# A change to a kernel

A Trainium2 kernel in raw Bass. Each change is traced through the code before it is run; then its result is given, and at the end why.

## The inputs

From the reference program:

~~~python
D_MODEL = 1024
BATCH = 1
SEQ = 256
DEPTH = 1
N_META = 16
CHUNK = 128
PAD_FRONT = CHUNK - N_META
D_MIX = D_MODEL
RET_HEADS = 4
RET_DK = D_MIX // 2 // RET_HEADS
RET_DV = D_MIX // 2 // RET_HEADS
MLSTM_HEADS = 4
MLSTM_DH = D_MIX // 2 // MLSTM_HEADS
CONV_K = 5
N_EXPERTS = 16
EC_CAPACITY = 2
D_FF = 128 * ((8 * D_MODEL // 3 + 127) // 128)
ROPE_BASE = 10000.0
EPS = 1e-6
NEG = -1e30
RET_QK = RET_HEADS * RET_DK
RET_V = RET_HEADS * RET_DV
ML_W = MLSTM_HEADS * MLSTM_DH
N_GATES = 4 * MLSTM_HEADS
PROJ_SIZES = (RET_QK, RET_QK, RET_V, RET_V, ML_W, ML_W, ML_W, ML_W, N_GATES)
PROJ_COLS = sum(PROJ_SIZES)
SPLIT_AT = tuple(int(s) for s in np.cumsum(PROJ_SIZES)[:-1])
DEPTH_2 = 2
N_EVEN = (DEPTH_2 + 1) // 2
N_ODD = DEPTH_2 // 2
NEG_INF = -1e30
Q_BLOCK = 128
FOX_WIDTH = D_MODEL // 2
FOX_HEAD_DIM = 64
FOX_HEADS = FOX_WIDTH // FOX_HEAD_DIM
SC_WIDTH = D_MODEL - FOX_WIDTH
SC_GROUPS = SC_WIDTH // 64
SC_K = 3
LRU_WIDTH = D_MODEL
LRU_BW = 256
RG_CONV_K = 4
def setup_inputs(seed=0):
    out = dict(first_inputs(seed))
    for name, value in second_inputs(seed + 1).items():
        if name != "x":
            out[name + "_2"] = value
    return out
def setup_inputs(seed=0):
    import zlib
    import numpy as np
    out = dict(_drawn_inputs(seed))
    spreads = {}
    factors = {'conv_b': 4.062,
     'g_mix_post_2': 2.719,
     'g_cross_pre_2': 3.533,
     'g_cross_post_2': 3.046,
     'g_ffn_pre_2': 2.792,
     'g_ffn_post_2': 4.259,
     'c_conv_b_2': 4.679,
     'c_b_a_2': 60.135,
     'c_b_i_2': 23.503}
    for name, (base, spread) in spreads.items():
        noise = np.random.default_rng([zlib.crc32(name.encode()), seed]).standard_normal(out[name].shape)
        drawn = base * np.exp(spread * noise) if base else spread * noise
        out[name] = jnp.asarray(drawn.astype(out[name].dtype))
    for name, factor in factors.items():
        out[name] = (out[name] * factor).astype(out[name].dtype)
    return out
~~~

## The kernel

This version passes the check below. Parts that the changes do not touch are left out, as marked.

~~~python
from contextlib import ExitStack
import numpy as np
import concourse.bass as bass
from concourse import mybir
P = 128
F32 = mybir.dt.float32
F32R = mybir.dt.float32r
U32 = mybir.dt.uint32
ALU = mybir.AluOpType
ACT = mybir.ActivationFunctionType
AX = mybir.AxisListType
D = 1024
KT = D // P
SEQ = 256
META = 16
T = META + SEQ
TT = (T + P - 1) // P
ROWS = [min(P, T - P * i) for i in range(TT)]
H = 4
# ... lines 20 to 27 left out
SLOTS = 11
SLOT = KT * 256
# ... lines 30 to 52 left out
def constants():
# ... lines 54 to 62 left out
    half = 64
# ... lines 64 to 67 left out
    rot = np.zeros((P, P), f)
# ... lines 69 to 91 left out
def build(nc, t, out, upto=99):
    with ExitStack() as ctx:
# ... lines 94 to 99 left out
        def S(name):
            if name not in sems:
                sems[name] = ctx.enter_context(nc.semaphore(name))
            return sems[name]
        bank = [ctx.enter_context(nc.psum_tensor(f"bank{i}", [P, 512], F32)) for i in range(8)]
        W = sb("weight_ring", SLOTS * SLOT)
# ... lines 106 to 108 left out
        SQ = sb("squares", KT * T)
# ... lines 110 to 118 left out
        def vec(name, i):
            tile, at, n = VEC_AT[name]
            return VC[:, tile * P + at + i:tile * P + at + i + 1]
# ... lines 122 to 128 left out
        def tiles(ap, n):
            return ap.rearrange("p (t n) -> p t n", t=n)
# ... lines 131 to 138 left out
        smax = small[:, 96:104]
# ... lines 140 to 146 left out
        uT = z(KT * T)
        QKP = z(8 * (T + 2 * PAD))
        NUM = QKP[:, 0:8 * T]
        QK = z(8 * T)
        mvT, moT, rqT, rkT, rvT, rgT = (z(H * T) for _ in range(6))
# ... lines 152 to 158 left out
        rot = z(P)
# ... lines 160 to 166 left out
        ret_rstd = QK[:, H * T:2 * H * T]
        HM = mvT
        RET = rvT
# ... lines 170 to 182 left out
        u2 = uT
# ... lines 184 to 188 left out
        ys = SQ[:, 0:512]
        Se = SQ[:, 512:512 + T]
# ... lines 191 to 200 left out
        fox_e = [cz(512), cz(512)]
        fox_nm = SQ[:, 0:512]
        fox_pt = [cz(512), cz(512)]
        fox_bar = SQ[:, 1280:1792]
        frow, frow2, frow3 = SQ[:, 512:768], SQ[:, 768:1024], SQ[:, 1024:1280]
# ... lines 206 to 220 left out
        A_CHUNKS = [("w_in", c) for c in (8, 9, 10, 11, 12, 13, 0, 1, 2, 3, 4, 5, 14, 15, 6, 7)]
        A_CHUNKS += [("w_out", c) for c in range(4)]
        NA = len(A_CHUNKS)
        C_CHUNKS = []
        for L in range(2):
            if L == 0:
                C_CHUNKS += [("ab", c) for c in range(12)]
# ... lines 228 to 235 left out
        A_USES = [len([k for k in range(NA) if k % SLOTS == s]) for s in range(SLOTS)]
        B_USES = [3 * EXP if s < ESLOTS else 0 for s in range(SLOTS)]
        def landed(s):
            return S(f"ring_landed{s}")
        class Projections:
            def __init__(self):
                self.entries = []
                self.taken = {"act": 0, "dve": 0}
                self.last = {}
            def add(self, bank_no, taker):
                before = self.last.get(bank_no)
                self.entries.append((bank_no, taker, before))
                self.taken[taker] += 1
                self.last[bank_no] = (taker, self.taken[taker])
# ... lines 250 to 256 stand in the diff
                if L == 0:
                    for k in range(12):
                        C["ab", k] = pj.add(k % 4, "act")
                    for k in range(4):
                        C["mix_out", 0, k] = pj.add(k % 4, "act")
                else:
                    for k in range(5):
                        C["c_in", k] = pj.add(k % 4, "act")
                    for k in range(8):
                        C["c_gates", k] = pj.add(k % 4, "act")
                    for k in range(5, 8):
                        C["c_in", k] = pj.add(k % 4, "act")
                    for k in range(4):
                        C["mix_out", 1, k] = pj.add(k % 4, "act")
                for k in range(4):
                    C["xq", L, k] = pj.add(k % 4, "act")
                for k in range(4):
                    C["xo", L, k] = pj.add(k % 4, "act")
                for k in range(FT // 2):
                    C["gate", L, k] = pj.add((2 * k) % 4, "dve")
                    C["up", L, k] = pj.add((2 * k + 1) % 4, "dve")
                for k in range(4):
                    C["down", L, k] = pj.add(k, "act")
        chunk_used = []
        for name, c in C_CHUNKS:
            L = int(name[-1]) if name[-1].isdigit() else None
            if name == "ab":
                entry = C["ab", c]
            elif name in ("ab_out", "c_out"):
                entry = C["mix_out", 0 if name == "ab_out" else 1, c]
            elif name == "c_in":
                entry = C["c_in", (c + 4) % 8]
            elif name in ("c_a", "c_i"):
                entry = C["c_gates", 3 if name == "c_a" else 7]
# ... lines 291 to 293 left out
            elif name[:-1] == "down":
                entry = C["down", L, 3]
            else:
                entry = C[name[:-1], L, c]
            chunk_used.append((S("proj_ready"), entry + 1))
        c_index = {key: k for k, key in enumerate(C_CHUNKS)}
# ... lines 300 to 303 left out
        def raw_slot(k):
            return W[:, (k % CSLOTS) * SLOT:(k % CSLOTS + 1) * SLOT]
        highs = rounded("weights_high_ring", "weight_ring", CSLOTS * SLOT, PSLOTS * SLOT)
        lows = rounded("weights_low_ring", "weight_ring", (CSLOTS + PSLOTS) * SLOT, PSLOTS * SLOT)
        x_high = rounded("input_high", "weight_ring", (CSLOTS + 2 * PSLOTS) * SLOT, SLOT)
        x_low = rounded("input_low", "squares", 0, SLOT)
        def part(ring, n):
            return ring[:, (n % PSLOTS) * SLOT:(n % PSLOTS + 1) * SLOT]
        def chunk_landed(eng, key):
            k = c_index[key]
# ... lines 314 to 316 left out
        def taken_after(who, k):
            return sum(1 for e in pj.entries[:k + 1] if e[1] == who)
        def pe_bank_free(pe, k):
            before = pj.entries[k][2]
            if before:
                pe.wait_ge(S(f"proj_taken_{before[0]}"), before[1])
        def proj_ready(eng, k):
            eng.wait_ge(S("proj_ready"), k + 1)
# ... lines 325 to 329 left out
        def _(sp):
# ... lines 331 to 348 left out
            for k, (name, c) in enumerate(A_CHUNKS):
                if k >= SLOTS:
                    sp.wait_ge(S("proj_ready"), 2 * (k - SLOTS + 1))
                src = w_in if name == "w_in" else w_out
                sp.dma_start(tiles(W[:, (k % SLOTS) * SLOT:(k % SLOTS + 1) * SLOT], KT),
                             src[:, :, 256 * c:256 * c + 256]).then_inc(landed(k % SLOTS), 16)
# ... lines 355 to 390 left out
            for s in range(ESLOTS):
                sp.wait_ge(S("proj_ready"), 2 * last_a_use(s))
                gate_load(0, s)
            sp.wait_ge(S("proj_ready"), 2 * NA)
# ... lines 395 to 446 left out
        def _(pool):
# ... lines 448 to 451 left out
            for name, dst in (("cos", cosT), ("sin", sinT), ("rot", rot)):
                pool.dma_start(dst, t[name]).then_inc(S("rotary_landed"), 16)
# ... lines 454 to 469 left out
            pool.wait_ge(S("proj_ready"), 2 * NA)
# ... lines 471 to 496 left out
        def _(pe):
            norms = [0]
            def norm_part(q, width):
                pe.wait_ge(S("norm_squares"), 4 * norms[0] + q + 1)
                sq = tiles(SQ[:, 0:KT * width], KT)
                for i in (2 * q, 2 * q + 1):
                    last = pe.matmul(bank[7][:, 0:width], ones[:], sq[:, i, :], start=(i == 0), stop=(i == KT - 1))
                if q == 3:
                    last.then_inc(S("norm_sum"), 1)
                    norms[0] += 1
            def norm_sum(width):
                for q in range(4):
                    norm_part(q, width)
            def column_tile(k, slot, off, moving, width, at=0, kt=KT, wait=True, done=True, fresh=None):
                if wait:
                    pe_bank_free(pe, k)
                w = tiles(W[:, slot * SLOT:(slot + 1) * SLOT], kt)
                for i in range(kt):
                    if fresh is not None:
                        pe.wait_ge(S("norm_out"), fresh + i + 1)
                    last = pe.matmul(bank[pj.entries[k][0]][:, at:at + width], w[:, i, off:off + P], moving[:, i, :],
                                     start=(i == 0), stop=(i == kt - 1))
                if done:
                    last.then_inc(S("proj_ready"), 1)
                return last
            def chunk_a(k):
                pe.wait_ge(landed(k % SLOTS), 16 * (k // SLOTS + 1))
# ... lines 524 to 538 left out
            norm_sum(T)
            u3 = tiles(uT, KT)
# ... lines 541 to 543 left out
            for g in range(2):
                for i in range(KT):
                    last = pe.matmul(bank[4 + g][0:8, 0:T], gw[:, i, 8 * g:8 * g + 8], u3[:, i, :],
# ... lines 547 to 551 left out
            def project_tile(n):
                k = n // 2
                if n % 2 == 0:
                    chunk_a(k)
                column_tile(A_FIRST[n], k % SLOTS, P * (n % 2), u3, T)
            def project_a(first, last_chunk):
                for n in range(2 * first, 2 * last_chunk):
                    project_tile(n)
            project_a(0, 6)
# ... lines 561 to 563 left out
                    for h in range(H):
                        last = pe.transpose(bank[dst_bank + j][0:ROWS[j], P * h:P * h + P],
                                            s3[:, h, P * j:P * j + ROWS[j]], ident[:])
                    last.then_inc(S("values_ready"), 1)
# ... lines 568 to 585 stand in the diff
            last.then_inc(S("acol_ready"), 1)
            qk = tiles(QK, 8)
            mv3 = tiles(mv, TT)
            def scores(q, k, gate, sem):
# ... lines 590 to 593 left out
            def stab(n):
                h, d = n // 2, n % 2
                r = 4 * d + h
                if n == 0:
                    pe.wait_ge(S("rotary_taken"), 2 * H)
# ... lines 599 to 601 left out
                pe.matmul(bank[7][:, 0:T], pick[0:8, P * r:P * r + P], sf[0:8, :], start=True, stop=True)\
                    .then_inc(S("stab_bcast"), 1)
            def span(d, j):
                return (P * j, T) if d == 0 else (0, min(T, P * (j + 1)))
# ... lines 606 to 611 stand in the diff
                r = 4 * d + h
                if n + 1 < 8:
                    stab(n + 1)
                project_tile(24 + n)
                pt = tiles(SQ[:, (n % 2) * 816:(n % 2 + 1) * 816], TT)
# ... lines 617 to 644 left out
            def head_variance(sq, first_bank, n):
                sq3 = tiles(sq, H)
                pe.wait_ge(S("hn_squares"), n + 1)
                for h in range(H):
                    last = pe.matmul(bank[first_bank + h][:, 0:T], ones[:], sq3[:, h, :], start=True, stop=True)
                last.then_inc(S("hn_var"), 1)
            rq3, rk3, rv3 = tiles(rqT, H), tiles(rkT, H), tiles(rv, TT)
            pe.wait_ge(S("rot_out"), 8)
            pe.wait_ge(S("args_ready"), 8)
            for h in range(H):
                scores(rq3[:, h, :], rk3[:, h, :], (S("m_probs"), 8) if h == 0 else (S("r_probs"), h), "r_scores")
                if h == 0:
                    pe.wait_ge(S("hm_ready"), 1)
                    pe.wait_ge(S("proj_taken_act"), 32)
                    head_mean(HM, 0)
                if h == 2:
                    head_variance(hm_squares, 0, 0)
                pt = tiles(SQ[:, (h % 2) * 816:(h % 2 + 1) * 816], TT)
                pe.wait_ge(S("r_probs"), h + 1)
                if h:
                    pe.wait_ge(S("ret_taken"), h)
                for j in range(TT):
                    last = pe.matmul(bank[7][:, 0:T], rv3[0:ROWS[j], j, P * h:P * h + P], pt[0:ROWS[j], j, :],
                                     start=(j == 0), stop=(j == TT - 1))
# ... lines 669 to 683 stand in the diff
            u23 = tiles(u2, KT)
            for j in range(TT):
                for i in range(KT):
                    last = pe.matmul(bank[4][0:ROWS[j], 16 * j:16 * j + 16], u23[:, i, P * j:P * j + ROWS[j]], rw[:, i, :],
# ... lines 688 to 690 left out
            for n in range(2 * TT):
                j, half = n // 2, n % 2
                b = [0, 1, 2, 3, 5, 6][n]
                for i in range(4):
                    last = pe.transpose(bank[b][0:ROWS[j], P * i:P * i + P], u23[:, 4 * half + i, P * j:P * j + ROWS[j]], ident[:])
# ... lines 696 to 711 left out
            norm_sum(256)
# ... lines 713 to 726 left out
            def hidden(e, first_bank, sem, use):
                for s in range(ESLOTS):
# ... lines 729 to 731 left out
                    w = W[:, s * DFF:(s + 1) * DFF].rearrange("p (f j) -> p f j", j=FT)
                    for c, (lo, hi) in enumerate(HCHUNKS):
                        for half in range(2):
                            last = pe.matmul(bank[first_bank + c][MPAD * half:MPAD * half + MPAD, 0:(hi - lo) * HF],
                                             xs3[:, s, :], w[:, lo:hi, HF * half:HF * half + HF],
# ... lines 737 to 753 left out
            with pe.Fori(0, EXP) as e:
# ... lines 755 to 776 left out
                for j in range(FT):
# ... lines 778 to 783 left out
                    for half in range(2):
                        last = pe.matmul(bank[6][MPAD * half:MPAD * half + MPAD, :], hidT[:, at:at + MPAD],
                                         W[:, j * D + 512 * half:j * D + 512 * half + 512],
# ... lines 787 to 793 left out
            pe.wait_ge(S("scatter_taken"), 8 * (EXP + 1))
            norm_sum(256)
            hn3 = tiles(hN, KT)
            outs = [8 * 5]
# ... lines 798 to 810 stand in the diff
            def post_normed(pairs):
                for k, one in enumerate(pairs):
                    one()
                    if k:
                        norm_part(k - 1, 256)
                norm_part(3, 256)
                outs[0] += 8
            def transpose_probs(n, e2, src, pairs):
# ... lines 819 to 821 left out
                for qi in range(2):
                    for m in range(2):
                        last = pe.transpose(bank[7][:, 256 * m + P * qi:256 * m + P * qi + P],
                                            src[:, 256 * qi + P * m:256 * qi + P * m + P], ident[:])
                last.then_inc(S("pt_ready"), 1)
            def split_landed(key):
                k = c_index[key]
# ... lines 829 to 840 left out
            def pair3(key, entry):
                high, low = (tiles(w, KT) for w in split_landed(key))
                xh, xl = tiles(x_high, KT), tiles(x_low, KT)
                pe_bank_free(pe, entry)
                for half in range(2):
                    c = slice(P * half, P * half + P)
                    last = three_passes(bank[pj.entries[entry][0]][:, 256 * half:256 * half + 256],
                                        [((high[:, i, c], low[:, i, c]), (xh[:, i, :], xl[:, i, :])) for i in range(KT)],
                                        True, True)
                last.then_inc(S("proj_ready"), 1)
            att = [0]
            for L in range(2):
                pre_normed()
                if L == 0:
# ... lines 855 to 857 left out
                    for i in range(KT):
                        last = pe.matmul(bank[6][0:8, 0:256], fw[:, i, :], hn3[:, i, :], start=(i == 0), stop=(i == KT - 1))
                    last.then_inc(S("fox_logits"), 1)
                    for k in range(4):
                        pair(("ab", k), C["ab", k], hn3)
                    for k in (4, 5):
                        s = chunk_landed(pe, ("ab", k))
                        pe_bank_free(pe, C["ab", k])
                        w = tiles(W[:, s * SLOT:(s + 1) * SLOT], KT)
                        for m in range(2):
                            for i in range(KT):
                                last = pe.matmul(bank[k % 4][:, 256 * m:256 * m + 256], hn3[:, i, P * m:P * m + P], w[:, i, :],
                                                 start=(i == 0), stop=(i == KT - 1))
                        last.then_inc(S("proj_ready"), 1)
                    q3, k3, v3 = tiles(fq, 4), tiles(fk, 4), fv
                    def fox_scores(n):
# ... lines 874 to 876 left out
                        for qi in range(2):
                            pe.matmul(bank[5][:, 256 * qi:256 * qi + 256], q3[r:r + 64, n // 2, P * qi:P * qi + P],
# ... lines 879 to 881 left out
                    pe.wait_ge(S("proj_taken_act"), taken_after("act", C["ab", 5]))
                    pe.wait_ge(S("fox_row_ready"), 1)
                    pe.wait_ge(S("fox_tables"), 32)
                    fox_scores(0)
                    for n in range(8):
# ... lines 887 to 894 stand in the diff
                        r = 64 * (n % 2)
                        for m in range(2):
                            at = 512 * (n // 4) + 256 * m + 64 * (n % 4)
                            last = pe.matmul(bank[4][r:r + 64, 0:256], v3[:, at:at + 64], fox_pt[n % 2][:, 256 * m:256 * m + 256],
# ... lines 899 to 902 left out
                else:
                    for k in range(5):
                        pair(("c_in", (k + 4) % 8), C["c_in", k], hn3, k == 0)
                    lu3 = tiles(lu, KT)
                    pe.wait_ge(S("lru_conv"), KT)
                    for k in range(8):
# ... lines 909 to 911 left out
                        w = tiles(W[:, s * SLOT:(s + 1) * SLOT], KT)
                        b = k % 4
                        pe_bank_free(pe, C["c_gates", k])
                        for half in range(2):
                            for i in range(2):
                                last = pe.matmul(bank[k % 4][:, 256 * half:256 * half + 256], w[:, 2 * b + i, P * half:P * half + P],
                                                 lu3[:, 2 * b + i, :], start=(i == 0), stop=(i == 1))
                        last.then_inc(S("proj_ready"), 1)
                    for k in range(5, 8):
                        pair(("c_in", (k + 4) % 8), C["c_in", k], hn3)
                    pe.wait_ge(S("mixed"), 3)
                y3 = tiles(yT, KT)
                post_normed([lambda k=k: pair(("ab_out" if L == 0 else "c_out", k), C["mix_out", L, k], y3)
                             for k in range(4)])
                pre_normed()
                for k in range(4):
                    pair((f"xq{L}", k), C["xq", L, k], hn3, k == 0)
                xq3 = tiles(xq, KT)
# ... lines 930 to 939 stand in the diff
                n0 = 8 + 4 * L
                cross_scores(n0)
                for n in range(n0, n0 + 4):
                    h = n % 4
                    if n < n0 + 3:
# ... lines 945 to 947 left out
                    if n == n0:
# ... lines 949 to 959 left out
                post_normed([lambda k=k: pair((f"xo{L}", k), C["xo", L, k], xo3) for k in range(4)])
                pre_normed()
                pair((f"gate{L}", 0), C["gate", L, 0], hn3, True)
# ... lines 963 to 968 left out
                for b in range(4):
                    pe_bank_free(pe, C["down", L, b])
                for c in range(FT // 2):
                    high, low = (tiles(w, 2) for w in split_landed((f"down{L}", c)))
                    pe.wait_ge(S("hidden_split"), L * (FT // 2) + c + 1)
                    for i in range(KT):
# ... lines 975 to 978 left out
                        if c == FT // 2 - 1 and i % 2 == 1:
                            last.then_inc(S("proj_ready"), 1)
                    if c < FT // 2 - 1:
                        last.then_inc(S("ffn_down_used"), 1)
                norm_sum(256)
# ... lines 984 to 986 left out
            for n in range(4):
                j, half = n // 2, n % 2
                for i in range(4):
                    last = pe.transpose(bank[n][:, P * i:P * i + P], x3[:, 4 * half + i, P * j:P * j + P], ident[:])
                last.then_inc(S("out_ready"), 1)
        @block.scalar
        def _(act):
            steps = [0]
            def after(ins):
                steps[0] += 1
                ins.then_inc(S("act_step"), 1)
                act.wait_ge(S("act_step"), steps[0])
# ... lines 999 to 1001 left out
            def squares_pair(q, src, width):
                act.activation(tiles(SQ[:, 0:KT * width], KT)[:, 2 * q:2 * q + 2, :], src, ACT.Square)\
# ... lines 1004 to 1009 left out
            def rstd(width):
                n = norms[0]
                norms[0] += 1
                act.wait_ge(S("norm_sum"), n + 1)
# ... lines 1014 to 1024 left out
            ht3, u3 = tiles(hT[:], KT), tiles(uT, KT)
# ... lines 1026 to 1055 left out
            def take(k, dst, func=ACT.Copy, scale=1.0, src=None):
                proj_ready(act, k)
                b = bank[pj.entries[k][0]]
                act.activation(dst, b[:, 0:T] if src is None else src(b), func, scale=scale)\
                   .then_inc(S("proj_taken_act"), 1)
            def values(dst, first, count):
                d3 = tiles(dst, TT)
                for j in range(TT):
                    act.wait_ge(S("values_ready"), count + j + 1)
                    act.activation(d3[0:ROWS[j], j, :], bank[4 + j][0:ROWS[j], :], ACT.Copy).then_inc(S("values_taken"), 1)
# ... lines 1066 to 1106 left out
            act.wait_ge(S("proj_taken_act"), 32)
            act.activation(QK[:, 0:H * T], rgT, ACT.Tanh, scale=0.5).then_inc(S("rg_tanh"), 1)
# ... lines 1109 to 1112 left out
            def hn_rstd(dst, first_bank, n):
# ... lines 1114 to 1118 left out
                act.activation(dst, dst, ACT.Exp, scale=-0.5).then_inc(S("hn_rstd"), 1)
            ret3 = tiles(RET, H)
            for h in range(H):
                if h == 1:
                    hn_squares(HM, hm_squares, 0)
                if h == 3:
                    hn_rstd(hm_rstd, 0, 0)
                act.wait_ge(S("ret_ready"), h + 1)
                act.activation(ret3[:, h, :], bank[7][:, 0:T], ACT.Copy).then_inc(S("ret_taken"), 1)
            hn_squares(RET, SQ[:, 0:H * T], 1)
            hn_rstd(ret_rstd, 4, 1)
# ... lines 1130 to 1135 left out
            for j in range(TT):
                last = act.activation(a3[0:ROWS[j], j, :], bank[4][0:ROWS[j], 16 * j:16 * j + 16], ACT.Exp,
                                      bias=smax[0:ROWS[j], j:j + 1], accum_out=ssum[0:ROWS[j], j:j + 1])
                last.then_inc(S("router_exps"), 1)
            ut3 = tiles(utok, TT)
            for n in range(2 * TT):
                j, half = n // 2, n % 2
                act.wait_ge(S("utok_ready"), n + 1)
                act.activation(ut3[0:ROWS[j], j, 512 * half:512 * half + 512], bank[[0, 1, 2, 3, 5, 6][n]][0:ROWS[j], :], ACT.Copy)\
# ... lines 1145 to 1152 left out
            act.wait_ge(S("norm_sum"), 3)
# ... lines 1154 to 1176 left out
            x3, hn3, y3 = tiles(xT, KT), tiles(hN, KT), tiles(yT, KT)
# ... lines 1178 to 1186 left out
            def post_norm(entries):
                for n, k in enumerate(entries):
                    proj_ready(act, k)
                    b = bank[pj.entries[k][0]]
                    squares_pair(n, tiles(b[:], 2), 256)
                    act.activation(hN[:, 512 * n:512 * n + 512], b[:], ACT.Copy).then_inc(S("proj_taken_act"), 1)
                rstd(256)
                outs[0] += 8
# ... lines 1195 to 1201 stand in the diff
                    last.then_inc(S("att_exps"), 1)
            def take_probs(n, dst):
                act.wait_ge(S("pt_ready"), n + 1)
                act.activation(dst, bank[7][:], ACT.Copy).then_inc(S("pt_taken"), 1)
            for L in range(2):
                pre_norm()
                if L == 0:
                    act.wait_ge(S("magnitudes"), 4)
                    after(act.activation(frow2[0:8], frow2[0:8], ACT.Exp, scale=-1.0))
                    act.activation(frow2[0:8], frow2[0:8], ACT.Ln, bias=1.0).then_inc(S("log_terms"), 1)
                    for k in range(6):
                        dst = (fq, fk, fv)[k // 2]
# ... lines 1214 to 1225 stand in the diff
                            ins.then_inc(S("att_out_taken"), 1)
                    act.wait_ge(S("att_out_taken"), 4)
                else:
# ... lines 1229 to 1232 left out
                    def gelu_in(k):
                        entry = C["c_in", 4 + k]
                        proj_ready(act, entry)
                        b = bank[pj.entries[entry][0]]
                        act.activation(SQ[:, 512 * k:512 * k + 512], b[:], ACT.Square).then_inc(S("gelu_square"), 1)
                        act.activation(lgate[:, 512 * k:512 * k + 512], b[:], ACT.Copy).then_inc(S("proj_taken_act"), 1)
                    def gelu_tanh(k):
                        act.wait_ge(S("gelu_cubic"), k + 1)
                        v = SQ[:, 512 * k:512 * k + 512]
# ... lines 1242 to 1246 left out
                    for k in range(8):
                        dst, hb = (ta, half_a) if k < 4 else (ti, half_i)
                        b = k % 4
                        proj_ready(act, C["c_gates", k])
                        src = bank[pj.entries[C["c_gates", k]][0]]
                        act.activation(dst[:, 512 * b:512 * b + 256], src[:, 0:256], ACT.Tanh, bias=hb[:, 2 * b:2 * b + 1], scale=0.5)
                        act.activation(dst[:, 512 * b + 256:512 * b + 512], src[:, 256:512], ACT.Tanh,
                                       bias=hb[:, 2 * b + 1:2 * b + 2], scale=0.5).then_inc(S("proj_taken_act"), 1)
                        if k < 4:
                            act.wait_ge(S("proj_taken_act"), taken_after("act", C["c_gates", k]))
# ... lines 1257 to 1275 left out
                n0 = 8 + 4 * L
                att_softmax(n0, att_e[0], 1.0 / 16, True)
                for n in range(n0, n0 + 4):
                    if n < n0 + 3:
                        att_softmax(n + 1, att_e[(n + 1) % 2], 1.0 / 16, True)
                    take_probs(n, att_pt[n % 2])
# ... lines 1282 to 1285 left out
                for k in range(FT // 2):
                    n = L * (FT // 2) + k
                    proj_ready(act, C["gate", L, k])
                    if k >= 2:
                        act.wait_ge(S("hidden_split"), n - 1)
                    act.activation(fth[k % 2], bank[pj.entries[C["gate", L, k]][0]][:], ACT.Tanh, scale=0.5)\
# ... lines 1292 to 1294 left out
            for n in range(4):
                j, half = n // 2, n % 2
                act.wait_ge(S("out_ready"), n + 1)
                act.activation(tiles(yT, 2)[:, j, 512 * half:512 * half + 512], bank[n][:], ACT.Copy).then_inc(S("out_rows"), 1)
        @block.vector
        def _(dve):
            steps = [0]
            def after(ins):
                steps[0] += 1
                ins.then_inc(S("dve_step"), 1)
                dve.wait_ge(S("dve_step"), steps[0])
            norms = [0]
            def norm_apply(src3, gain, layer_at, dst3, width):
                n = norms[0]
                for i in range(KT):
                    last = dve.scalar_tensor_tensor(out=dst3[:, i, :], in0=src3[:, i, :], scalar=vec(gain, layer_at + i),
# ... lines 1311 to 1318 left out
            ht3, u3 = tiles(hT[:], KT), tiles(uT, KT)
# ... lines 1320 to 1368 left out
            for i in range(8):
                dve.wait_ge(S("proj_taken_act"), i + 1)
# ... lines 1371 to 1384 left out
            def unit_args(n):
                h, d = n // 2, n % 2
                r = 4 * d + h
                pt = tiles(SQ[:, (n % 2) * 816:(n % 2 + 1) * 816], TT)
# ... lines 1389 to 1402 left out
            def unit_probs(n):
                h, d = n // 2, n % 2
                pt = tiles(SQ[:, (n % 2) * 816:(n % 2 + 1) * 816], TT)
# ... lines 1406 to 1413 left out
            dve.wait_ge(S("rotary_landed"), 48)
            dve.wait_ge(S("qk_ready"), 8)
            for n in range(8):
                src = tiles(rqT if n < H else rkT, H)[:, n % H, :]
                tmp = SQ[:, (n % 2) * T:(n % 2 + 1) * T]
                dve.wait_ge(S("rotary_ready"), n + 1)
                dve.tensor_tensor(tmp, bank[7][:, 0:T], sinT, ALU.mult).then_inc(S("rotary_taken"), 1)
                after(dve.tensor_tensor(src, src, cosT, ALU.mult))
                dve.wait_ge(S("rotary_taken"), n + 1)
# ... lines 1423 to 1448 left out
            dve.wait_ge(S("proj_taken_act"), 28)
# ... lines 1450 to 1459 left out
            def head_apply(src, rstd, n, gain, out_tile):
                s3, rs = tiles(src, H), tiles(rstd, H)
                dve.wait_ge(S("hn_rstd"), n + 1)
                for h in range(H):
                    last = dve.scalar_tensor_tensor(out=u3[:, out_tile + h, :], in0=s3[:, h, :], scalar=vec(gain, h), in1=rs[:, h, :],
                                                    op0=ALU.mult, op1=ALU.mult)
                return last
            for h in range(H):
# ... lines 1468 to 1470 left out
                pt = tiles(SQ[:, (h % 2) * 816:(h % 2 + 1) * 816], TT)
# ... lines 1472 to 1474 left out
                if h == 0:
                    head_centre(HM, 0, 0)
            head_apply(HM, hm_rstd, 0, "mlstm_gn_g", H).then_inc(S("y_ready"), 1)
# ... lines 1478 to 1486 stand in the diff
                dve.tensor_tensor(ht3[:, i, :], ht3[:, i, :], bank[pj.entries[k][0]][:, 0:T], ALU.add)\
                   .then_inc(S("proj_taken_dve"), 1)
            if upto < 2:
# ... lines 1490 to 1494 left out
            dve.tensor_reduce(smax[:, 0:2], b3[:, 0:2, :], AX.X, ALU.max, negate=True).then_inc(S("router_max"), 1)
            dve.tensor_reduce(smax[0:ROWS[2], 2:3], b3[0:ROWS[2], 2:3, :], AX.X, ALU.max, negate=True).then_inc(S("router_max"), 1)
# ... lines 1497 to 1539 left out
            dve.wait_ge(S("norm_sum"), 3)
# ... lines 1541 to 1565 left out
            x3, hn3, y3 = tiles(xT, KT), tiles(hN, KT), tiles(yT, KT)
            wait_rstd()
            norm_apply(ht3[:, :, META:T], "final_norm_g", 0, x3, 256)
            def pre_norm(gain, L):
                wait_rstd()
                norm_apply(x3, gain, 8 * L, hn3, 256)
            scaled = [0]
            def post_norm(gain, L):
                wait_rstd()
                for i in range(KT + 1):
                    if i < KT:
                        scaled[0] += 1
                        dve.scalar_tensor_tensor(out=hn3[:, i, :], in0=hn3[:, i, :], scalar=vec(gain, 8 * L + i),
                                                 in1=RSTD[:, 0:256], op0=ALU.mult, op1=ALU.mult).then_inc(S("post_scaled"), 1)
                    if i:
                        dve.wait_ge(S("post_scaled"), scaled[0] - (i < KT))
                        dve.tensor_tensor(x3[:, i - 1, :], x3[:, i - 1, :], hn3[:, i - 1, :], ALU.add).then_inc(S("norm_out"), 1)
            def att_normalise(n, buf):
                s = slice(2 * (n % 2), 2 * (n % 2) + 2)
                dve.wait_ge(S("att_exps"), 2 * n + 2)
# ... lines 1586 to 1591 left out
            def split_weights_to(end):
                while splits[0] < len(split_chunks) and split_chunks[splits[0]] < end:
# ... lines 1594 to 1600 left out
                    cols = slice(256 * POOL_TILES, SLOT)
# ... lines 1602 to 1604 left out
            for L in range(2):
                pre_norm("g_mix_pre_2", L)
                if L == 0:
# ... lines 1608 to 1618 left out
                    def fox_args(n):
# ... lines 1620 to 1624 left out
                        ins = dve.scalar_tensor_tensor(out=fox_e[n % 2], in0=bank[5][:], scalar=0.125, in1=fox_nm, op0=ALU.mult, op1=ALU.add)
                        ins.then_inc(S("att_scores_taken"), 1)
                        dve.wait_ge(S("att_scores_taken"), n + 1)
                        dve.tensor_reduce(smax[:, 2 * (n % 2):2 * (n % 2) + 2], tiles(fox_e[n % 2], 2), AX.X, ALU.max, negate=True)\
                           .then_inc(S("att_max"), 1)
                    fox_args(0)
                    for n in range(8):
                        if n < 7:
                            fox_args(n + 1)
                        att_normalise(n, fox_e[n % 2])
                        if n == 7:
                            cu3, fu3, fb3 = tiles(cu, 4), tiles(fu, 4), tiles(fb, 4)
                            dve.memset(cu3[:, :, 0:2], 0.0)
                            dve.wait_ge(S("proj_taken_act"), taken_after("act", C["ab", 11]))
                            after(dve.tensor_tensor(cu3[:, :, 2:258], tiles(fc, 4), fu3, ALU.mult))
                            for i in range(4):
                                ins = dve.tensor_scalar(fu3[:, i, :], cu3[:, i, 0:256], vec("ab_conv_w_2", i), None, ALU.mult)
                            after(ins)
                            for tap in (1, 2):
                                for i in range(4):
                                    ins = dve.scalar_tensor_tensor(out=fu3[:, i, :], in0=cu3[:, i, tap:tap + 256],
                                                                   scalar=vec("ab_conv_w_2", 4 * tap + i), in1=fu3[:, i, :],
# ... lines 1647 to 1651 left out
                else:
                    lup3, lu3, lg3 = tiles(lup, KT), tiles(lu, KT), tiles(lgate, KT)
                    ta3, ti3, lr3, sq3 = tiles(ta, KT), tiles(ti, KT), tiles(lr, KT), tiles(SQ[:, 0:2048], KT)
                    dve.memset(lup3[:, :, 0:3], 0.0).then_inc(S("lru_pads"), 1)
                    for k in range(4):
                        dve.wait_ge(S("proj_taken_act"), taken_after("act", C["c_in", k]))
                        for i in (2 * k, 2 * k + 1):
                            after(dve.tensor_scalar(lu3[:, i, :], lup3[:, i, 0:256], vec("c_conv_w_2", i), vec("c_conv_b_2", i),
                                                    ALU.mult, ALU.add))
                            for tap in (1, 2, 3):
                                ins = dve.scalar_tensor_tensor(out=lu3[:, i, :], in0=lup3[:, i, tap:tap + 256],
                                                               scalar=vec("c_conv_w_2", 8 * tap + i), in1=lu3[:, i, :],
# ... lines 1664 to 1667 left out
                    def gelu_cubic(k):
                        v, x = SQ[:, 512 * k:512 * k + 512], lgate[:, 512 * k:512 * k + 512]
                        dve.wait_ge(S("gelu_square"), k + 1)
                        after(dve.tensor_scalar(v, v, 0.044715, 1.0, ALU.mult, ALU.add))
                        dve.wait_ge(S("proj_taken_act"), taken_after("act", C["c_in", 4 + k]))
                        dve.tensor_tensor(v, v, x, ALU.mult).then_inc(S("gelu_cubic"), 1)
                    def gelu_out(k):
                        c = slice(512 * k, 512 * k + 512)
                        dve.wait_ge(S("gelu_tanh"), k + 1)
                        after(dve.scalar_tensor_tensor(out=SQ[:, c], in0=SQ[:, c], scalar=1.0, in1=lgate[:, c], op0=ALU.add, op1=ALU.mult))
                        return dve.scalar_tensor_tensor(out=yT[:, c], in0=SQ[:, c], scalar=0.5, in1=lu[:, c], op0=ALU.mult, op1=ALU.mult)
# ... lines 1679 to 1681 left out
                    dve.wait_ge(S("proj_taken_act"), taken_after("act", C["c_gates", 7]))
# ... lines 1683 to 1696 left out
                post_norm("g_mix_post_2", L)
                pre_norm("g_cross_pre_2", L)
                n0 = 8 + 4 * L
                def cross_max(n):
# ... lines 1701 to 1711 stand in the diff
                post_norm("g_cross_post_2", L)
                pre_norm("g_ffn_pre_2", L)
                dve.wait_ge(S("norm_out"), 40 + 8 * 6 * L + 8 * 6 - 8)
                after(dve.tensor_copy(x_high, hN))
                dve.tensor_tensor(x_low, hN, x_high, ALU.subtract).then_inc(S("input_split"), 1)
                split_weights_to(ffn_at + 4)
                for k in range(FT // 2):
# ... lines 1719 to 1721 left out
                    dve.scalar_tensor_tensor(out=fth[k % 2], in0=fth[k % 2], scalar=1.0, in1=bank[pj.entries[kg][0]][:],
                                             op0=ALU.add, op1=ALU.mult).then_inc(S("proj_taken_dve"), 1)
                    dve.wait_ge(S("proj_taken_dve"), taken_after("dve", kg))
                    proj_ready(dve, ku)
                    hid_k = fth[k % 2]
                    dve.scalar_tensor_tensor(out=hid_k, in0=hid_k, scalar=0.5, in1=bank[pj.entries[ku][0]][:],
# ... lines 1728 to 1735 left out
_INS = ["x", "meta_tokens", "mix_norm_g", "w_in", "b_gates", "conv_w", "conv_b", "ret_decay_logit", "ret_gn_g",
# ... lines 1737 to 1754 left out
~~~

## The check

Each version is built for the chip and then run in the instruction-level simulator with its race detector on. The run must end, and the outputs must be finite and agree with the reference within bounds. A version can fail by a data race, a semaphore race, a deadlock, NaN or inf, wrong values, a read of memory that it has not written, or a refusal by the build. The simulator fills memory that was never written with NaN and refuses most reads of bytes that still belong to an earlier tile.

## Change 1, to the kernel above

~~~diff
--- before.py
+++ after.py
@@ -250,7 +250,7 @@
                 return len(self.entries) - 1
         pj = Projections()
         A_FIRST = [pj.add(k % 2, "act") for k in range(32)]
-        A_OUT = [pj.add(k % 2, "dve") for k in range(8)]
+        A_OUT = [pj.add(k % 4, "dve") for k in range(8)]
         if True:
             C = {}
             for L in range(2):
@@ -568,18 +568,18 @@
             pe.wait_ge(S("proj_taken_act"), 12)
             pe.wait_ge(S("gates_taken"), 2)
             values_to_tokens(mvT, 4)
-            project_a(6, 12)
+            project_a(6, 8)
+            pe.wait_ge(S("rotary_landed"), 48)
+            for n in range(2 * H):
+                project_tile(16 + n)
+                pe.wait_ge(S("proj_taken_act"), 13 + n)
+                if n:
+                    pe.wait_ge(S("rotary_taken"), n)
+                src = tiles(rqT if n < H else rkT, H)[:, n % H, :]
+                pe.matmul(bank[7][:, 0:T], rot, src, start=True, stop=True).then_inc(S("rotary_ready"), 1)
             pe.wait_ge(S("values_taken"), TT)
             pe.wait_ge(S("proj_taken_act"), 24)
             values_to_tokens(rvT, 4)
-            pe.wait_ge(S("rotary_landed"), 48)
-            for n in range(2 * H):
-                if n == 0:
-                    pe.wait_ge(S("values_taken"), 2 * TT)
-                else:
-                    pe.wait_ge(S("rotary_taken"), n)
-                src = tiles(rqT if n < H else rkT, H)[:, n % H, :]
-                pe.matmul(bank[7][:, 0:T], rot, src, start=True, stop=True).then_inc(S("rotary_ready"), 1)
             pe.wait_ge(S("gate_rows_ready"), 1)
             for j in range(TT):
                 last = pe.transpose(bank[3][0:ROWS[j], 8 * j:8 * j + 8], Bb[0:8, P * j:P * j + ROWS[j]], ident[0:8, 0:8])
@@ -606,6 +606,7 @@
             pe.wait_ge(S("acol_taken"), 1)
             pe.wait_ge(S("tables_landed"), 7 * 16)
             stab(0)
+            pe.wait_ge(S("values_taken"), 2 * TT)
             scores(qk[:, 0, :], qk[:, H, :], (S("qk_ready"), 8), "m_scores")
             for n in range(8):
                 h, d = n // 2, n % 2
@@ -669,15 +670,34 @@
                 last.then_inc(S("ret_ready"), 1)
             pe.wait_ge(S("ret_taken"), H)
             head_mean(RET, 4)
-            head_variance(SQ[:, 0:H * T], 4, 1)
-            pe.wait_ge(S("y_ready"), 2)
-            for k in range(16, NA):
-                chunk_a(k)
-                for half in range(2):
-                    column_tile(A_OUT[2 * (k - 16) + half], k % SLOTS, P * half, u3, T)
+            def out_part(n, first, end):
+                k = 16 + n // 2
+                if n % 2 == 0 and first == H:
+                    chunk_a(k)
+                if first == H:
+                    pe_bank_free(pe, A_OUT[n])
+                w = tiles(W[:, (k % SLOTS) * SLOT:(k % SLOTS + 1) * SLOT], KT)
+                for i in range(first, end):
+                    if n == 0 and i < H:
+                        pe.wait_ge(S("y_ready"), 2 + i)
+                    last = pe.matmul(bank[pj.entries[A_OUT[n]][0]][:, 0:T], w[:, i, P * (n % 2):P * (n % 2) + P], u3[:, i, :],
+                                     start=(i == H), stop=(i == H - 1))
+                if first == 0:
+                    last.then_inc(S("proj_ready"), 1)
+            pe.wait_ge(S("y_ready"), 1)
+            for n in range(4):
+                if n == 2:
+                    head_variance(SQ[:, 0:H * T], 4, 1)
+                out_part(n, H, KT)
+            for n in range(KT):
+                if n >= 4:
+                    out_part(n, H, KT)
+                out_part(n, 0, H)
+                if n >= 3 and n % 2 == 1:
+                    norm_part((n - 3) // 2, T)
+            norm_part(3, T)
             if upto < 2:
                 return
-            norm_sum(T)
             pe.wait_ge(S("norm_out"), 16)
             pe.wait_ge(S("router_w_landed"), 16)
             rw = tiles(RW[:], KT)
@@ -798,13 +818,15 @@
             def norm_done():
                 outs[0] += 8
                 pe.wait_ge(S("norm_out"), outs[0])
-            def pair(key, entry, moving, fresh=False):
+            def pair(key, entry, moving, fresh=False, halves=(0, 1)):
                 s = chunk_landed(pe, key)
-                pe_bank_free(pe, entry)
-                for half in range(2):
+                if 0 in halves:
+                    pe_bank_free(pe, entry)
+                for half in halves:
                     last = column_tile(entry, s, P * half, moving, 256, at=256 * half, wait=False, done=False,
                                        fresh=outs[0] - 8 if fresh and half == 0 else None)
-                last.then_inc(S("proj_ready"), 1)
+                if 1 in halves:
+                    last.then_inc(S("proj_ready"), 1)
             def pre_normed():
                 norm_sum(256)
                 outs[0] += 8
@@ -887,8 +909,10 @@
                         if n < 7:
                             fox_scores(n + 1)
                         if n < 6:
-                            pair(("ab", 6 + n), C["ab", 6 + n], hn3)
+                            pair(("ab", 6 + n), C["ab", 6 + n], hn3, halves=(0,))
                         transpose_probs(n, None, fox_e[n % 2], None)
+                        if n < 6:
+                            pair(("ab", 6 + n), C["ab", 6 + n], hn3, halves=(1,))
                         pe.wait_ge(S("pt_taken"), n + 1)
                         if n and n % 2 == 0:
                             pe.wait_ge(S("att_out_taken"), n // 2)
@@ -930,10 +954,10 @@
                 kk = kT2[:, 2048 * L:2048 * L + 2048]
                 def cross_scores(n):
                     h = n % 4
-                    pe.wait_ge(S("att_exps"), 2 * n)
+                    pe.wait_ge(S("att_exps"), 2 * n - 2)
                     for qi in range(2):
                         for i in range(2):
-                            last = pe.matmul(bank[5][:, 256 * qi:256 * qi + 256], xq3[:, 2 * h + i, P * qi:P * qi + P],
+                            last = pe.matmul(bank[4 + n % 2][:, 256 * qi:256 * qi + 256], xq3[:, 2 * h + i, P * qi:P * qi + P],
                                              kk[:, 256 * (2 * h + i):256 * (2 * h + i) + 256], start=(i == 0), stop=(i == 1))
                     last.then_inc(S("att_scores"), 1)
                 pe.wait_ge(S("proj_taken_act"), taken_after("act", C["xq", L, 3]))
@@ -1195,7 +1219,7 @@
             def att_softmax(n, buf, scale, from_bank):
                 act.wait_ge(S("att_max"), n + 1)
                 for qi in range(2):
-                    src = (bank[5] if from_bank else buf)[:, 256 * qi:256 * qi + 256]
+                    src = (bank[4 + n % 2] if from_bank else buf)[:, 256 * qi:256 * qi + 256]
                     last = act.activation(buf[:, 256 * qi:256 * qi + 256], src, ACT.Exp,
                                           bias=smax[:, 2 * (n % 2) + qi:2 * (n % 2) + qi + 1], scale=scale,
                                           accum_out=ssum[:, 2 * (n % 2) + qi:2 * (n % 2) + qi + 1])
@@ -1214,12 +1238,12 @@
                         take(C["ab", k], dst[:, 512 * (k % 2):512 * (k % 2) + 512], src=lambda b: b[:])
                     att_softmax(0, fox_e[0], 1.0, False)
                     for n in range(8):
+                        if n < 7:
+                            att_softmax(n + 1, fox_e[(n + 1) % 2], 1.0, False)
+                        take_probs(n, fox_pt[n % 2])
                         if n < 6:
                             dst = (fb, fc, fu)[n // 2]
                             take(C["ab", 6 + n], dst[:, 512 * (n % 2):512 * (n % 2) + 512], src=lambda b: b[:])
-                        if n < 7:
-                            att_softmax(n + 1, fox_e[(n + 1) % 2], 1.0, False)
-                        take_probs(n, fox_pt[n % 2])
                         if n % 2 == 1:
                             act.wait_ge(S("att_out"), n + 1)
                             ins = act.activation(y3[:, n // 2, :], bank[4][:, 0:256], ACT.Copy)
@@ -1478,9 +1502,16 @@
             dve.wait_ge(S("rg_tanh"), 1)
             after(dve.scalar_tensor_tensor(out=rgT, in0=QK[:, 0:H * T], scalar=1.0, in1=rgT, op0=ALU.add, op1=ALU.mult))
             head_centre(RET, 4, 1)
-            after(head_apply(RET, ret_rstd, 1, "ret_gn_g", 0))
-            dve.scalar_tensor_tensor(out=uT[:, 0:H * T], in0=uT[:, 0:H * T], scalar=0.5, in1=rgT, op0=ALU.mult,
-                                     op1=ALU.mult).then_inc(S("y_ready"), 1)
+            rg3, ret3, rs3 = tiles(rgT, H), tiles(RET, H), tiles(ret_rstd, H)
+            dve.wait_ge(S("hn_rstd"), 2)
+            for h in range(H + 1):
+                if h < H:
+                    dve.scalar_tensor_tensor(out=u3[:, h, :], in0=ret3[:, h, :], scalar=vec("ret_gn_g", h), in1=rs3[:, h, :],
+                                             op0=ALU.mult, op1=ALU.mult).then_inc(S("ret_scaled"), 1)
+                if h:
+                    dve.wait_ge(S("ret_scaled"), h)
+                    dve.scalar_tensor_tensor(out=u3[:, h - 1, :], in0=u3[:, h - 1, :], scalar=0.5, in1=rg3[:, h - 1, :],
+                                             op0=ALU.mult, op1=ALU.mult).then_inc(S("y_ready"), 1)
             for i in range(KT):
                 k = A_OUT[i]
                 proj_ready(dve, k)
@@ -1701,11 +1732,13 @@
                     dve.wait_ge(S("att_scores"), n + 1)
                     s = slice(2 * (n % 2), 2 * (n % 2) + 2)
                     if n > n0:
-                        dve.wait_ge(S("att_exps"), 2 * n)
-                    after(dve.tensor_reduce(smax[:, s], tiles(bank[5][:], 2), AX.X, ALU.max, negate=True))
+                        dve.wait_ge(S("att_exps"), 2 * n - 2)
+                    after(dve.tensor_reduce(smax[:, s], tiles(bank[4 + n % 2][:], 2), AX.X, ALU.max, negate=True))
                     dve.tensor_scalar(smax[:, s], smax[:, s], 1.0 / 16, None, ALU.mult).then_inc(S("att_max"), 1)
+                cross_max(n0)
                 for n in range(n0, n0 + 4):
-                    cross_max(n)
+                    if n < n0 + 3:
+                        cross_max(n + 1)
                     att_normalise(n, att_e[n % 2])
                 ffn_at = c_index[f"gate{L}", 0]
                 split_weights_to(ffn_at + 2)
~~~

### Trace

1. Hunks in order.
 - `A_OUT` moves from banks 0–1 to 0–3 (`k % 4`).
 - Rotary matmuls on bank 7 are interleaved with `project_tile(16..23)`; the `values_taken` 2*TT wait leaves the rotary loop.
 - That wait reappears before the first `scores`.
 - Output projection is split by `out_part` (tiles 4–7, then 0–3); the norm is interleaved on bank 7.
 - `pair` gains `halves`; the fox loop puts `transpose_probs` between halves.
 - `cross_scores`, `att_softmax` and `cross_max` use bank `4 + n % 2`, with waits of 2n-2 in `cross_scores` and `cross_max`.
 - ACT moves the fox `take` after `take_probs`.
 - DVE splits the retention output per head with the new semaphore `ret_scaled`; `y_ready` now reaches 5.
 - DVE runs `cross_max(n + 1)` ahead of `att_normalise(n)`.

2. `A_OUT` banks. Entries 0 and 1 have before = ("act", 31) and ("act", 32). Entries 2 and 3 have None, so `pe_bank_free` waits for nothing. Can banks 2 and 3 still be read then? `head_mean(HM, 0)` and `head_variance(hm_squares, 0, 0)` fill banks 0–3. The latter is read by ACT in `hn_rstd(hm_rstd, 0, 0)`, the former by DVE in `head_centre(HM, 0, 0)`. PE first executes `pe.wait_ge(S("y_ready"), 1)`, incremented after `head_apply(HM, ...)`, which waits `hn_rstd` ≥ 1. Both readers precede it, so the missing wait is covered. Entries 4–7 wait `proj_taken_dve` 1–4.

3. Rotary loop. Chunks 0–3 of `w_in` are entries 6–9 of `A_CHUNKS`, so tiles 12–15 are rq and 16–19 are rk. n=0: project tile 16, wait taken ≥ 13, meaning tile 12 = rq head 0. n=4: project tile 20, wait ≥ 17, tile 16 = rk head 0. n=7: project tile 23, wait ≥ 20, tile 19. Each source is written before it is read. Bank 7 is guarded by `rotary_taken` ≥ n.

4. Can the loop deadlock? PE n=1 needs `rotary_taken` 1, and DVE gives it after `qk_ready` 8 and `rotary_ready` 1. The conv starts from `proj_taken_act` 1–8, available before tile 12. The ACT lines around the takes and the writer of `qk_ready` (left out) decide whether ACT would first need rv values; nothing printed shows such a need. Whether unseen ACT code touches `SQ[:, 0:2*T]`, where DVE puts `tmp`, is also not shown.

5. Removed wait. `values_taken` 2*TT stood at n == 0 of the rotary loop. `values_to_tokens(rvT, 4)` fills banks 4–6; its own waits (TT and 24) stay. The next printed use of banks above 3 is `stab(0)` on bank 7, guarded by `rotary_taken` 2*H, then `scores`, preceded by the new wait. `acol` uses bank 3. The guard arrives in time for `scores`.

6. `out_part` accumulation. `start=(i == H)`, `stop=(i == H - 1)`: n=0 opens bank 0 with tiles 4–7, n=1 bank 1, then `head_variance(..., 4, 1)` on banks 4–7, n=2 bank 2, n=3 bank 3. Do the four open groups disturb each other? The Trainium skill's PSUM page says `first_mm` clears bits only in the bank its output is in, so four open groups in four banks are independent. Then n=0, tiles 0–3, wait `y_ready` 2, 3, 4, 5; DVE gives 1 for HM plus one per head, total 5. Counts match.

7. Weights and counts. `chunk_a` runs once each for 16–19 (n=0, 2, 4, 6, first == H); they lie in slots 5–8. `proj_ready` is incremented only in the second part, in n order, so entries stay in step; chunk 16 is finished at 34, both halves read. PE matmuls complete in order by the skill's TensorE page.

8. Interleaved norm. After n=3, `norm_part(0)` waits for squares of tiles 0 and 1, whose projections finished at n=0 and n=1; n=5 and n=7 take parts 1 and 2, then part 3. There is no cycle. Bank 7 had variance, read by ACT before `hn_rstd` 2; `y_ready` 5 at n=0 implies that. Could the new squares overwrite `SQ[:, 0:H*T]` while `head_variance` reads it? The squares need the updated residual, hence `proj_ready` of `A_OUT[0]`, issued after `head_variance` on PE.

9. DVE per-head output. h=0: `u3[:,0]` scaled, `ret_scaled` 1. h=1: scale tile 1, wait ≥ 1, gate tile 0. h=4: wait ≥ 4, gate tile 3. `rgT` is completed by `after`, and `ret_rstd` by `hn_rstd` ≥ 2. The same-engine read-after-write that the skill warns about carries a semaphore in each trip. PE reads tiles 4–7 meanwhile, which are disjoint bytes. The operands are all SBUF of one shape, with a pointer scalar in the scaling as elsewhere.

10. Fox halves. n=0: PE half 0 of ab 6 into bank 2, transpose to bank 7, half 1, then `proj_ready`. The half-1 start clears bits, but half 0 is finished and its data stays. ACT does `att_softmax(1)`, `take_probs(0)`, then the take; PE waits `pt_taken` 1 only after half 1. n=4 needs ab 6 taken, done in ACT trip 0; n=5 needs ab 7, trip 1. DVE needs ab 11 at n=7, ACT takes it at n=5. `fox_pt` reuse at n=2 is behind `att_out` ≥ 2 at n=1. No circular wait appears.

11. Cross attention, L=0: n=8 on bank 4, wait `att_exps` ≥ 14 (fox left 16); n=9 bank 5, ≥ 16; n=10 bank 4, ≥ 18, the exps of 8; n=11 bank 5, ≥ 20. DVE's read of the bank precedes ACT's through `att_max`. `smax` slot n%2 was last read by n-2, done at 2n-2. `cross_max(9)` needs `att_scores` 10, issued by PE before the transpose of 8, so DVE's look-ahead does not block. L=1 starts with n=12, bank 4, count 24 already.

12. Is bank 4 otherwise free? Fox output in bank 4 is read by ACT before `att_out_taken` 4, which precedes its later squares that PE waits on. The bank of the cross attention output stands in left-out lines; if it were 4, scores of n+1 or n+2 would collide. No printed line shows that.

13. `att_softmax(n + 1)` can now run beside `att_normalise(n)`: `att_e` and `ssum` halves differ by parity, and ACT has passed `take_probs(n - 1)`, so the n-1 buffers are read out.

14. No fault follows from the printed lines. The riskiest new access is the unguarded first write of banks 2 and 3 by `out_part`, closed by `pe.wait_ge(S("y_ready"), 1)`. The remaining doubt is the unseen cross output bank and the unseen ACT order around the rotary loop. The forecast is a pass.

Verdict before the run: it passes the check (chance of passing: 80 in 100).

### Result

The version passed the check.

## Why change 1 passed

A near version failed with a data race:

~~~text
PsumBankConflict: PSUM bank conflict (core 0): PE WRITE(bank4) and the earlier Activation READ(bank4) both use PSUM bank 4, partitions 0-31, and nothing orders them: the earlier instruction is Activation instruction #78 and engine PE is only synchronized with Activation instructions through #77.
Prior Instruction I-6819 : ACT Activation wait:S[values_ready]>=4 out=[dt.float32@arena_set+14624:[[24960, 128], [1, 512]]] in=[dt.float32@bank4_set:[[512, 128], [1, 512]], 0, 1, 0] func=ActivationFunctionType.Copy  update:S[values_taken]++1
[cut]
~~~

From that version to this one (the hunks that bear on the fault; 6 others are left out):

~~~diff
--- before.py
+++ after.py
@@ -607,4 +607,5 @@
             pe.wait_ge(S("tables_landed"), 7 * 16)
             stab(0)
+            pe.wait_ge(S("values_taken"), 2 * TT)
             scores(qk[:, 0, :], qk[:, H, :], (S("qk_ready"), 8), "m_scores")
             for n in range(8):
~~~

The most fragile place is the moved `pe.wait_ge(S("values_taken"), 2 * TT)`. Before the change it stood at n == 0 of the rotary loop, after `values_to_tokens(rvT, 4)`. The rotary loop now runs earlier, so the wait left with it, and ACT's copies out of banks 4 to 6 would have had no guard in the printed PE code before the first `scores`. The change puts the wait back between `stab(0)` and the first `scores`.

In the hunk shown, the near version lacks exactly that line; six other hunks also differ and are not shown. Its message names an Activation read of bank 4 with `values_ready` >= 4 and an update of `values_taken`. With TT = 3 the second `values` call starts at 4, so this is the j = 0 copy of the second batch. PE was synchronized only through #77, the instruction before it. The PE writer is cut from the message; it is likely the first `scores`, whose body is left out. The remaining waits before it, such as `acol_taken` and `tables_landed`, did not order the read in that run.

With the wait, 2 * TT = 6 requires all six copies to be complete. The rule is in the Trainium skill's PSUM page: two engines must not access one bank and quadrant at once, so guards go by bank. A chip run of the near version: not run.

The trace in hindsight. The forecast was right. Step 5 decided it: it listed the removed `values_taken` wait, named banks 4 to 6 and found the replacement before `scores`. It rested on the left-out body of `scores`; the near message supports bank 4 there as likely. Step 14 ranked banks 2 and 3 as the riskiest access, while the near run failed on bank 4. Steps 4 and 12 left doubts on unseen lines: the ACT order around the rotary loop and the bank of the cross attention output. The pass settles both for the simulator only.

To carry over. When a block of PE work moves ahead of a producer whose PSUM banks another engine drains, list each wait that moves or disappears with it, and find the first later write to those banks that still needs the drain count.
